# A change to a kernel

A Trainium2 kernel in Tile for eight cores. Each change is traced through the code before it is run; then its result is given, and at the end why.

## The inputs

From the reference program:

~~~python
D_MODEL = 2048
BATCH = 1
SEQ = 256
DEPTH = 1
CHUNK = 64
EPS = 1e-6
M_HEADS = 8
M_QK_DIM = 128
M_V_DIM = D_MODEL // M_HEADS
M_CONV = 4
M_QK = M_HEADS * M_QK_DIM
M_V = M_HEADS * M_V_DIM
A_HEADS = 32
A_KV_HEADS = 4
A_HEAD_DIM = D_MODEL // A_HEADS
A_Q = A_HEADS * A_HEAD_DIM
A_KV = A_KV_HEADS * A_HEAD_DIM
WINDOW = 128
WINDOW_CHUNKS = WINDOW // CHUNK
P_HEADS = 8
P_KEYS = 128
P_EXPERTS = P_KEYS * P_KEYS
P_TOPK = 16
P_QDIM = 256
P_HALF = P_QDIM // 2
P_TOKEN_BLOCK = 128
IN_SPLITS = (M_QK, M_QK, M_V, M_V, M_HEADS, M_HEADS, A_Q, A_KV, A_KV, D_MODEL, D_MODEL)
N_IN = M_QK * 2 + M_V * 2 + M_HEADS * 2 + A_Q + A_KV * 2 + D_MODEL * 2
kernel_name = "hybrid_mlstm_swa_sink_peer_block"
_drawn_inputs = setup_float32
def setup_float32(seed: int = 0) -> dict:
    key = jax.random.key(0)
    ks = jax.random.split(key, 20)
    f32 = jnp.float32
    L = DEPTH
    def nrm(k, shape, scale):
        return jax.random.normal(k, shape, f32) * scale
    return {
        'x': jax.random.normal(ks[0], (BATCH, SEQ, D_MODEL), f32),
        'norm1_w': 1.0 + nrm(ks[1], (L, D_MODEL), 0.02),
        'w_in': nrm(ks[2], (L, D_MODEL, N_IN), D_MODEL ** -0.5),
        'conv_w': nrm(ks[3], (L, M_CONV, 2 * M_QK), M_CONV ** -0.5),
        'b_igate': nrm(ks[4], (L, M_HEADS), 0.1),
        'b_fgate': 3.0 + 3.0 * jax.random.uniform(ks[5], (L, M_HEADS), f32),
        'mlstm_norm_w': 1.0 + nrm(ks[6], (L, M_V_DIM), 0.02),
        'q_norm_w': 1.0 + nrm(ks[7], (L, A_HEAD_DIM), 0.02),
        'k_norm_w': 1.0 + nrm(ks[8], (L, A_HEAD_DIM), 0.02),
        'sinks': nrm(ks[9], (L, A_HEADS), 0.5),
        'w_proj_m': nrm(ks[10], (L, M_V, D_MODEL), M_V ** -0.5),
        'w_proj_a': nrm(ks[11], (L, A_Q, D_MODEL), A_Q ** -0.5),
        'w_out': nrm(ks[12], (L, D_MODEL, D_MODEL), D_MODEL ** -0.5),
        'norm2_w': 1.0 + nrm(ks[13], (L, D_MODEL), 0.02),
        'w_peer_q': nrm(ks[14], (L, D_MODEL, P_HEADS * P_QDIM), D_MODEL ** -0.5),
        'sub_keys': nrm(ks[15], (L, 2, P_KEYS, P_HALF), P_HALF ** -0.5),
        'expert_u': nrm(ks[16], (L, P_EXPERTS, D_MODEL), D_MODEL ** -0.5),
        'expert_v': nrm(ks[17], (L, P_EXPERTS, D_MODEL), P_HEADS ** -0.5),
    }
def setup_float32(seed=0):
    import zlib
    import numpy as np
    out = dict(_drawn_inputs(seed))
    spreads = {}
    factors = {'b_igate': 64.0,
     'mlstm_norm_w': 10.242,
     'q_norm_w': 8.0,
     'k_norm_w': 7.537,
     'sinks': 8.0,
     'norm2_w': 8.895}
    for name, (base, spread) in spreads.items():
        noise = np.random.default_rng([zlib.crc32(name.encode()), seed]).standard_normal(out[name].shape)
        drawn = base * np.exp(spread * noise) if base else spread * noise
        out[name] = __import__('jax').numpy.asarray(drawn.astype(out[name].dtype))
    for name, factor in factors.items():
        out[name] = (out[name] * factor).astype(out[name].dtype)
    return out
def setup_inputs():
    return {k: jnp.asarray(v).astype(jnp.bfloat16) for k, v in setup_float32(0).items()}
~~~

## The kernel

This version passes the check below. Parts that the changes do not touch are left out, as marked.

~~~python
from contextlib import ExitStack
from concourse import mybir
import concourse.bass as bass
ACT = mybir.ActivationFunctionType
ALU = mybir.AluOpType
AX = mybir.AxisListType
BF = mybir.dt.bfloat16
HF = mybir.dt.float16
F32 = mybir.dt.float32
U16 = mybir.dt.uint16
GROUPS = [list(range(8))]
EPS = 1e-6
KB = 1024
# ... lines 14 to 25 left out
def kernel(tc, ins, outs):
    nc = tc.nc
    V, A, PE, PL, SP = nc.vector, nc.scalar, nc.tensor, nc.gpsimd, nc.sync
    out = outs[0]
    es = ExitStack()
    big = es.enter_context(tc.sbuf_pool(name="big", bufs=1))
    cst = es.enter_context(tc.sbuf_pool(name="cst", bufs=1))
    ptr = es.enter_context(tc.psum_pool(name="ptr", bufs=2))
    pmm = es.enter_context(tc.psum_pool(name="pmm", bufs=6))
    def at(shape, dt, kb, name):
        return big.tile(shape, dt, name=name, offset=int(kb * KB))
    cur = {"scr": 35 * KB}
    def scr(shape, dt, name, zone="scr"):
        n = 1
        for d in shape[1:]:
            n *= d
        n *= 4 if dt == F32 else 2
        n = (n + 31) // 32 * 32
        o = cur[zone]
        cur[zone] = o + n
        return big.tile(shape, dt, name=name, offset=o)
    def mm(name="mm", shape=(128, 512), dt=F32):
        return pmm.tile(list(shape), dt, name=name, tag="mm")
    def trt(shape, name="tr", dt=HF):
        return ptr.tile(list(shape), dt, name=name, tag="tr")
    ET = mybir.EngineType
    SYNC = mybir.DependencyInfo(mybir.DependencyClass.Sync, mybir.DependencyReason.DATA)
    def after(inst, dep):
        tc.add_manual_dep(getattr(inst, "ins", inst), getattr(dep, "ins", dep).name, SYNC, reason="load order")
        return inst
    pid = nc.partition_id()
    es.enter_context(tc.manual_schedule(engines={ET.PE, ET.Activation, ET.DVE, ET.SP, ET.Pool}))
    uT = [at([128, 8, 4, 32, 2], BF, 4 * j, f"uT{j}") for j in range(16)]
    us = {}
    wqk = at([128, 16, 256], BF, 64, "wqk")
    wvm = at([128, 16, 256], BF, 72, "wvm")
    wom = at([128, 16, 256], BF, 80, "wom")
    wqa = at([128, 16, 256], BF, 88, "wqa")
    wkv = at([128, 16, 128], BF, 96, "wkv")
# ... lines 65 to 75 stand in the diff
    onesf = cst.tile([128, 128], F32, name="onesf")
    tri = scr([128, 128], F32, "tri")
    mbig = scr([128, 128], BF, "mbig")
    io2 = cst.tile([128, 128, 2], HF, name="io2")
    io16 = cst.tile([128, 16], HF, name="io16")
    epst = cst.tile([128, 1], F32, name="epst")
    stg = scr([16, 128], BF, "stg")
    stgb = scr([16, 128], BF, "stgb")
    smol = cst.tile([128, 6], BF, name="smol")
    skn = scr([128, 2, 128], BF, "skn")
    zer = scr([128, 128], BF, "zer")
    V.memset(ident[:], 0.0)
    V.memset(zer[:], 0.0)
    V.memset(stgb[:], 0.0)
    V.memset(epst[:], EPS)
    V.memset(onesf[:], 1.0)
    V.memset(mbig[:], 0.0)
    xin = ins["x"][0].rearrange("(b p) d -> p b d", p=128)
    win = ins["w_in"][0].rearrange("(k p) c -> p k c", p=128)
# ... lines 95 to 104 stand in the diff
                        in_=us[j][:, 4 * h:4 * h + 4, :].bitcast(F32).rearrange("p g (b x) -> p g b x", x=32))
    SP.dma_start(out=xt[:, 0, :], in_=xin[:, 0, :])
    SP.dma_start(out=xt[:, 1, :], in_=xin[:, 1, :])
    A.preload_act_table_set("natural_log_exp_and_others")
    A.dma_start(out=stg[:], in_=ins["norm1_w"][0].rearrange("(k p) -> k p", p=128))
    A.dma_start(out=stgb[4:12, :], in_=ins["conv_w"][0].rearrange("j (a c) -> j a c", a=2)[:, :, bass.ds(pid * 128, 128)])
    A.dma_start(out=stgb[12:13, 0:64], in_=ins["q_norm_w"][0:1, :])
    A.dma_start(out=stgb[13:14, 0:64], in_=ins["k_norm_w"][0:1, :])
    PL.affine_select(out=ident[:], in_=ident[:], pattern=[[-1, 128]], compare_op=ALU.not_equal, fill=1.0, base=0, channel_multiplier=1)
    PL.dma_start(out=smol[:, 0:1], in_=ins["b_igate"][0].partition_broadcast(128))
    PL.dma_start(out=smol[:, 1:2], in_=ins["b_fgate"][0].partition_broadcast(128))
    PL.dma_start(out=smol[:, 2:6], in_=ins["sinks"][0].partition_broadcast(128))
# ... lines 117 to 124 stand in the diff
    SP.dma_start(out=wqk[:, :, 0:128], in_=win[:, :, bass.ds(pid * 128, 128)])
    SP.dma_start(out=wqk[:, :, 128:256], in_=win[:, :, bass.ds(pid * 128 + 1024, 128)])
    SP.dma_start(out=wvm[:], in_=win[:, :, bass.ds(pid * 256 + 2048, 256)])
    SP.dma_start(out=wom[:], in_=win[:, :, bass.ds(pid * 256 + 4096, 256)])
    SP.dma_start(out=wg[1][:], in_=win[:, :, bass.ds(pid * 256 + 10768, 256)])
    SP.dma_start(out=wg[0][:], in_=win[:, :, bass.ds(pid * 256 + 8720, 256)])
# ... lines 131 to 137 stand in the diff
    PL.affine_select(out=mbig[:], in_=mbig[:], pattern=[[1, 128]], compare_op=ALU.is_ge, fill=1e30, base=0, channel_multiplier=-1)
    PL.iota(io2[:], pattern=[[1, 128], [0, 2]], base=0, channel_multiplier=0, allow_small_or_imprecise_dtypes=True)
    PL.iota(io16[:], pattern=[[1, 16]], base=0, channel_multiplier=0, allow_small_or_imprecise_dtypes=True)
    dmy = cst.tile([128, 8], F32, name="dmy")
    ss = cst.tile([128, 2, 2], F32, name="ss")
# ... lines 143 to 181 stand in the diff
        for k in range(16):
            PE.matmul(o, lhsT=xnT[:, k, lo:lo + n], rhs=w[:, k, :], start=(k == 0), stop=(k == 15))
    def trn(o, w, c0):
        for k in range(16):
            PE.matmul(o, lhsT=w[:, k, c0:c0 + 128], rhs=xnT[:, k, :], start=(k == 0), stop=(k == 15))
    class Exchange:
        def __init__(self, *dsts):
# ... lines 189 to 225 stand in the diff
    PE.matmul(Fp[:, 1:2], lhsT=tri[:], rhs=lf[:, 1:2], start=False, stop=True)
    Fs = cst.tile([128, 2], F32, name="Fs")
# ... lines 228 to 237 stand in the diff
    vt2 = trt([128, 16], "vt2", BF)
    PE.transpose(vt2[:], stgb[:], ident[0:16, 0:16])
    V.tensor_copy(vec[:, 16:32], vt2[:])
    n2p = trt([128, 2, 2], "n2p", BF)
    for m in range(2):
        PE.transpose(n2p[:, m, 0:1], n2row[:].rearrange("o (q m) -> o m q", m=2)[:, m, :], ident[0:1, 0:1])
    V.tensor_copy(vec[:, 16:18], n2p[:, :, 0])
    kqs = cst.tile([64, 1], F32, name="kqs")
    V.scalar_tensor_tensor(out=kqs[:], in0=vec[0:64, 28:29], scalar=0.125, in1=vec[0:64, 29:30], op0=ALU.mult, op1=ALU.mult)
    mln = cst.tile([128, 2], F32, name="mln")
    V.tensor_scalar(out=mln[:], in0=vec[:, 18:20], scalar1=0.5, scalar2=None, op0=ALU.mult)
    cdg = at([128, 8, 128], BF, 176.5, "cdg")
    for j in range(8):
        V.tensor_scalar(out=cdg[:, j, :], in0=ident[:], scalar1=vec[:, 20 + 2 * (j % 4) + j // 4:21 + 2 * (j % 4) + j // 4], scalar2=None, op0=ALU.mult)
# ... lines 252 to 258 stand in the diff
    mrow = scr([1, 256], F32, "mrow")
    V.tensor_tensor_scan(out=mrow[:], data0=arow[:], data1=arow[:], initial=0.0, op0=ALU.max, op1=ALU.max)
    kn = scr([128, 2, 64], HF, "kn")
    for b in range(2):
        V.tensor_scalar(out=kn[:, b, :], in0=kv[:, b * 128:b * 128 + 64], scalar1=n10[:, 8 + b:9 + b], scalar2=None, op0=ALU.mult)
# ... lines 264 to 273 stand in the diff
    PE.matmul(Mb[:, 128:256], lhsT=onesf[0:1, :], rhs=mrow[:, 128:256], start=True, stop=True)
    PE.matmul(Mb[:, 256:384], lhsT=onesf[0:1, :], rhs=mrow[:, 128:256], start=True, stop=False)
    PE.matmul(Mb[:, 256:384], lhsT=ident[:], rhs=mbig[:], start=False, stop=True)
    for b in range(2):
        PE.matmul(Mb[:, 384 + b:385 + b], lhsT=mrow[:, b * 128:b * 128 + 128], rhs=onesf[0:1, 0:1], start=True, stop=True)
    kt = trt([64, 256], "kt")
    for b in range(2):
        PE.transpose(kt[:, b * 128:b * 128 + 128], kn[:, b, :], idh[:])
    kTa = scr([64, 256], HF, "kTa")
    V.tensor_scalar(out=kTa[:], in0=kt[:], scalar1=kqs[:], scalar2=None, op0=ALU.mult)
    qt = trt([64, 4, 256], "qt")
    for h in range(4):
        for b in range(2):
            PE.transpose(qt[:, h, b * 128:b * 128 + 128], qn[:, b * 4 + h, :], idh[:])
    qTa = scr([64, 4, 256], HF, "qTa")
    V.tensor_copy(qTa[:], qt[:])
    flo = cst.tile([128, 2], F32, name="flo")
    V.scalar_tensor_tensor(out=flo[:], in0=Mb[:, 384:386], scalar=-1.0, in1=Fs[:], op0=ALU.mult, op1=ALU.subtract)
    V.tensor_scalar(out=flo[:], in0=flo[:], scalar1=20.0, scalar2=None, op0=ALU.min)
    A.activation(flo[:], flo[:], ACT.Exp)
# ... lines 294 to 303 stand in the diff
        L = Lp[:].rearrange("p (h s) -> p h s", h=4)
        for h in range(4):
            if b == 0:
                PE.matmul(L[:, h, :], lhsT=qTa[:, h, 0:128], rhs=kTa[:, 0:128], start=True, stop=True)
            else:
                PE.matmul(L[0:64, h, :], lhsT=qTa[:, h, 128:192], rhs=kTa[:, 64:192], start=True, stop=True)
# ... lines 310 to 312 left out
        mx = scr([128, 4], F32, f"mx{b}")
        V.tensor_reduce(out=mx[:], in_=L, axis=AX.X, op=ALU.max)
        V.tensor_tensor(out=mx[:], in0=mx[:], in1=smol[:, 2:6], op=ALU.max)
        se = scr([128, 4], F32, f"se{b}")
        V.tensor_tensor(out=se[:], in0=smol[:, 2:6], in1=mx[:], op=ALU.subtract)
        V.tensor_scalar(out=mx[:], in0=mx[:], scalar1=-1.0, scalar2=None, op0=ALU.mult)
        pe = scr([128, 4, 128], HF, f"pe{b}")
        zz = scr([128, 4], F32, f"zz{b}")
        for h in range(4):
# ... lines 322 to 331 stand in the diff
            PE.matmul(cv[:, a * 256:a * 256 + 256], lhsT=cdg[:, 4 * a + j, :], rhs=cin[:, a, j:j + 256], start=(j == 0), stop=(j == 3))
    th = scr([128, 512], F32, "th")
    A.activation(th[:], cv[:], ACT.Tanh, scale=0.5)
    for b in range(2):
        pe, zz, se = pes[b]
        V.tensor_tensor(out=zz[:], in0=zz[:], in1=se[:], op=ALU.add)
        V.reciprocal(zz[:], zz[:])
        for h in range(4):
            V.tensor_scalar(out=pe[:, h, :], in0=pe[:, h, :], scalar1=zz[:, h:h + 1], scalar2=None, op0=ALU.mult)
    qkT = scr([128, 512], HF, "qkT")
    V.scalar_tensor_tensor(out=qkT[:], in0=th[:], scalar=1.0, in1=cv[:], op0=ALU.add, op1=ALU.mult)
    nat(vp[:, 256:512], wvm, 128)
    hT = [scr([128, 512], HF, "hmT"), scr([128, 512], HF, "haT")]
    pTs = []
    for b in range(2):
        pe = pes[b][0]
        pt = trt([128, 4, 128], "pt")
        for h in range(4):
            PE.transpose(pt[:, h, :], pe[:, h, :], idh[:])
# ... lines 351 to 357 stand in the diff
        pT = pTs[b]
        Op = mm("Op")
        O = Op[:].rearrange("p (h t) -> p h t", h=4)
        if b == 0:
            PE.matmul(Op[:], lhsT=vd[:, 0, :, :], rhs=pT[:], start=True, stop=True)
        else:
            PE.matmul(O[:, :, 0:64], lhsT=vd[:, 1, :, :], rhs=pT[:, :, 0:64], start=True, stop=True)
            PE.matmul(O[:, :, 64:128], lhsT=vd[:, 2, :, :], rhs=pT[:, :, 64:128], start=True, stop=True)
        for e in range(2):
# ... lines 367 to 375 stand in the diff
    PT = scr([128, 384], HF, "PT")
# ... lines 377 to 383 stand in the diff
    nps = []
    for b in range(2):
        np_ = mm("np_")
        nps.append(np_)
        PE.matmul(np_[:, 0:257], lhsT=PT[:, b * 128:b * 128 + 128], rhs=vau[:, 0, :], start=True, stop=(b == 0))
        if b == 1:
            PE.matmul(np_[:, 0:257], lhsT=PT[:, 256:384], rhs=vau[:, 1, :], start=False, stop=True)
        j3 = scr([128, 256], BF, f"j3{b}")
        A.activation(j3[:], np_[:, 0:256], ACT.Square, scale=1.0 / 16, accum_out=st4[:, b, 0:1])
        V.tensor_copy(st4[:, b, 1:2], np_[:, 256:257])
    V.scalar_tensor_tensor(out=st4[:, :, 1:2], in0=st4[:, :, 1:2], scalar=-1.0, in1=st4[:, :, 1:2], op0=ALU.mult, op1=ALU.max)
    V.tensor_tensor(out=st4[:, :, 1:2], in0=st4[:, :, 1:2], in1=flo[:].unsqueeze(2), op=ALU.max)
    V.scalar_tensor_tensor(out=st4[:, :, 2:3], in0=st4[:, :, 1:2], scalar=EPS, in1=st4[:, :, 1:2], op0=ALU.mult, op1=ALU.mult)
    V.scalar_tensor_tensor(out=st4[:, :, 2:3], in0=st4[:, :, 2:3], scalar=1e-18, in1=st4[:, :, 0:1], op0=ALU.max, op1=ALU.add)
    A.preload_act_table_set("natural_log_exp_and_others")
    A.activation(st4[:, :, 3:4], st4[:, :, 2:3], ACT.Ln)
    A.activation(st4[:, :, 3:4], st4[:, :, 3:4], ACT.Exp, scale=-0.5)
    for b in range(2):
        V.scalar_tensor_tensor(out=hn[:, b * 256:b * 256 + 256], in0=nps[b][:, 0:256], scalar=st4[:, b, 3:4], in1=so[:, b * 256:b * 256 + 256], op0=ALU.mult, op1=ALU.mult)
    sg = [None, None]
    def gate(z, mid=None):
        gg = mm("gg")
        trn(gg[:, 0:256], wg[z], 0)
        if mid:
# ... lines 408 to 414 stand in the diff
        ht = trt([128, 2, 256], "ht")
        for j in range(2):
            for b in range(2):
                PE.transpose(ht[:, j, b * 128:b * 128 + 128], hn[:, b * 256 + j * 128:b * 256 + j * 128 + 128], idh[:])
        for j in range(2):
# ... lines 420 to 428 stand in the diff
    st_ = trt([128, 2, 128], "st_", BF)
    for c in range(2):
        PE.transpose(st_[:, c, :], skn[:, c, :], ident[:])
    V.tensor_copy(skT[:], st_[:])
    wo = at([128, 16, 256], BF, 64, "wo")
    wpq = at([128, 16, 256], BF, 72, "wpq")
    def woload(a):
        return SP.dma_start(out=wo[:, :, 64 * a:64 * a + 64], in_=kp(ins["w_out"][0])[:, :, bass.ds(pid * 64 + 512 * a, 64)])
# ... lines 437 to 449 stand in the diff
        for m in range(2):
            zp = mm("zp", (128, 256))
            c = slice(m * 256, m * 256 + 256)
            for k in range(16):
                PE.matmul(zp[:], lhsT=wpj[z][:, k, m * 128:m * 128 + 128],
                          rhs=hall[z][:, k // 2, (k % 2) * 256:(k % 2) * 256 + 256], start=(k == 0), stop=(k == 15))
# ... lines 456 to 465 stand in the diff
        return SP.dma_start(out=vt_[j][:], in_=vin[:, j, :])
    msg = [cst.tile([128, 256], BF, name=f"msg{m}") for m in range(2)]
    sso = cst.tile([128, 2], F32, name="sso")
    x2s = at([128, 512], F32, 168.5, "x2s")
    x2b = at([128, 512], BF, 172.5, "x2b")
    xps = [mm("xp", (128, 256)) for m in range(2)]
    for j in range(2):
        for m in range(2):
            xp = xps[m]
            if j == 0:
                for b in range(2):
                    PE.matmul(xp[:, b * 128:b * 128 + 128], lhsT=xown[:, b, :].rearrange("p (q m) -> p m q", m=2)[:, m, :], rhs=ident[:], start=(b == 0), stop=False)
            for r in range(8):
                PE.matmul(xp[:], lhsT=wo[:, 2 * r + j, :].rearrange("p (q m) -> p m q", m=2)[:, m, :], rhs=yall[j][:, r, :], start=False, stop=(j == 1 and r == 7))
    sp2 = mm("sp2")
    for m in range(2):
# ... lines 482 to 496 stand in the diff
        after(d[0], hist[-n])
        hist.append(d[-1])
    for j in (1, 2):
        metered(uload, j)
    for m in range(2):
        A.copy(x2b[:, m * 256:m * 256 + 256], xps[m][:])
    x2r = cst.tile([128, 2, 256], BF, name="x2r")
    xrt = trt([128, 2, 256], "xrt", BF)
    for m in range(2):
        for b in range(2):
            PE.transpose(xrt[:, b, m * 128:m * 128 + 128], x2b[:, m * 256 + b * 128:m * 256 + b * 128 + 128], ident[:])
    A.copy(x2r[:].rearrange("p b (q m) -> p b m q", m=2), xrt[:].rearrange("p b (m q) -> p b m q", m=2))
    ssx = cst.tile([128, 2], F32, name="ssx")
    V.tensor_reduce(out=ssx[:], in_=ssr[:].rearrange("p r b -> p b r"), axis=AX.X, op=ALU.add)
    rs2 = cst.tile([128, 2], F32, name="rs2")
    A.activation(rs2[:], ssx[:], ACT.Ln, scale=1.0 / 2048, bias=epst[:])
    A.activation(rs2[:], rs2[:], ACT.Exp, scale=-0.5)
    dgs = []
    for b in range(2):
        dg = at([128, 128], F32, 173.5 + 0.5 * b, f"dg{b}")
        V.tensor_scalar(out=dg[:], in0=identf[:], scalar1=rs2[:, b:b + 1], scalar2=None, op0=ALU.mult)
        dgs.append(dg)
    qqs = [mm("qq", (128, 256)) for m in range(2)]
    rp = mm("rp")
    rb = cst.tile([128, 256], BF, name="rb")
    for j in range(2):
        for m in range(2):
            if (j, m) == (0, 1):
                for b in range(2):
                    PE.matmul(rp[:, b * 128:b * 128 + 128], lhsT=onesf[:], rhs=dgs[b][:], start=True, stop=True)
                V.tensor_copy(rb[:], rp[:, 0:256])
            for r in range(8):
                PE.matmul(qqs[m][:], lhsT=wpq[:, 2 * r + j, m * 128:m * 128 + 128], rhs=xall[j][:, r, :], start=(j == 0 and r == 0), stop=(j == 1 and r == 7))
    qf = at([128, 512], F32, 170.5, "qf")
    for m in range(2):
        A.copy(qf[:, m * 256:m * 256 + 256], qqs[m][:])
    xs = at([128, 16, 256], HF, 136, "xs")
    for j in range(2):
        for q in range(2):
            V.tensor_tensor(out=xs[:].rearrange("p (r j) t -> p j r t", j=2)[:, j, 4 * q:4 * q + 4, :], in0=xall[j][:, 4 * q:4 * q + 4, :],
                            in1=rb[:].unsqueeze(1).to_broadcast([128, 4, 256]), op=ALU.mult)
    sc = mm("sc")
    for b in range(2):
        for c in range(2):
# ... lines 541 to 548 stand in the diff
    bst = cst.tile([128, 2, 16], F32, name="bst")
    pos = cst.tile([128, 2, 16], U16, name="pos")
    pab = cst.tile([128, 2, 2, 16], U16, name="pab")
    pabf = cst.tile([128, 2, 2, 16], HF, name="pabf")
    msg2 = [cst.tile([128, 3, 16], HF, name=f"msg2{b}") for b in range(2)]
    def topk(b):
# ... lines 555 to 563 left out
        V.tensor_tensor(out=cd[:], in0=v16[:, b, 0, :].unsqueeze(2).to_broadcast([128, 16, 16]), in1=v16[:, b, 1, :].unsqueeze(1).to_broadcast([128, 16, 16]), op=ALU.add)
# ... lines 565 to 577 left out
        V.scalar_tensor_tensor(out=nm[:], in0=bst[:, b, 0:1], scalar=-1.0, in1=rs2[:, b:b + 1], op0=ALU.mult, op1=ALU.mult)
        ge = cst.tile([128, 16], F32, name=f"ge{b}")
        gz = cst.tile([128, 1], F32, name=f"gz{b}")
        A.activation(ge[:], bst[:, b, :], ACT.Exp, scale=rs2[:, b:b + 1], bias=nm[:], accum_out=gz[:])
        A.preload_act_table_set("gelu_and_others")
        V.tensor_scalar(out=pab[:, b, 0, :], in0=pos[:, b, :], scalar1=4, scalar2=None, op0=ALU.logical_shift_right)
        V.tensor_scalar(out=pab[:, b, 1, :], in0=pos[:, b, :], scalar1=15, scalar2=None, op0=ALU.bitwise_and)
        V.tensor_copy(pabf[:, b, :, :], pab[:, b, :, :])
        eq = at([128, 2, 16, 16], HF, 134 + b, f"eq{b}")
        V.tensor_tensor(out=eq[:], in0=pabf[:, b, :, :].unsqueeze(3).to_broadcast([128, 2, 16, 16]),
                        in1=io16[:].unsqueeze(1).unsqueeze(1).to_broadcast([128, 2, 16, 16]), op=ALU.is_equal)
        V.tensor_tensor(out=eq[:], in0=eq[:], in1=l16[:, b, :, :].unsqueeze(2).to_broadcast([128, 2, 16, 16]), op=ALU.mult)
        with nc.allow_low_precision("integers below 128 are exact in float16"):
# ... lines 591 to 601 stand in the diff
    O1 = [at([128, 64, 16, 2], HF, 128 + 4 * b, f"O1_{b}") for b in range(2)]
    idx = [cst.tile([128, 3, 128], HF, name=f"idx{b}") for b in range(2)]
    pend = {}
    def upair(jp):
        up = mm("up")
# ... lines 607 to 615 left out
    def routea(b):
        irs[b] = cst.tile([128, 3, 8, 16], HF, name=f"ir{b}")
        A.copy(irs[b][:], iall[b][:].rearrange("p r (g k) -> p g r k", k=16))
    def routeb(b):
        ir = irs[b]
        it = trt([128, 3, 128], "it")
        for q in range(3):
            PE.transpose(it[:, q, :], ir[:, q, :, :].rearrange("p r k -> p (r k)"), idh[:])
        A.copy(idx[b][:], it[:])
    def oneh1(b):
        V.tensor_tensor(out=O1[b][:], in0=idx[b][:, 0, :].rearrange("p (a b) -> p a b", b=2).unsqueeze(2).to_broadcast([128, 64, 16, 2]),
                        in1=io1[:].unsqueeze(1).to_broadcast([128, 64, 16, 2]), op=ALU.is_equal)
        V.tensor_tensor(out=O1[b][:], in0=O1[b][:], in1=idx[b][:, 2, :].rearrange("p (a b) -> p a b", b=2).unsqueeze(2).to_broadcast([128, 64, 16, 2]), op=ALU.mult)
    def onehot(g):
        b, t0 = g // 4, (g % 4) * 32
        O2 = at([128, 16, 128, 2], HF, 168.5 + 8 * (g % 3), f"O2_{g}")
        V.tensor_tensor(out=O2[:], in0=idx[b][:, 1, t0:t0 + 32].rearrange("p (a b) -> p a b", b=2).unsqueeze(2).to_broadcast([128, 16, 128, 2]),
                        in1=io2[:].unsqueeze(1).to_broadcast([128, 16, 128, 2]), op=ALU.is_equal)
        pend[g] = O2
    def gmat(g):
        b, t0 = g // 4, (g % 4) * 32
        Gp = mm("Gp")
        for t in range(32):
            PE.matmul(Gp[:, t * 16:t * 16 + 16], lhsT=pend[g][:, t // 2, :, t % 2], rhs=O1[b][:, (t0 + t) // 2, :, t % 2], start=True, stop=True)
        A.copy(Gs[b][:, :, t0:t0 + 32], Gp[:].rearrange("p (t i) -> p i t", i=16))
    def pmul(b, c):
        V.tensor_tensor(out=P[b][:, 4 * c:4 * c + 4, :], in0=Gs[b][:, 4 * c:4 * c + 4, :], in1=GA[:, 4 * c:4 * c + 4, b * 128:b * 128 + 128], op=ALU.mult)
    metered(uload, 3)
    ut(1)
    metered(uload, 4)
    upair(0)
    ut(2)
    metered(vload, 0)
    metered(uload, 5)
# ... lines 650 to 654 left out
    ut(3)
    metered(uload, 6)
# ... lines 657 to 659 left out
    ut(4)
# ... lines 661 to 665 left out
    ut(5)
# ... lines 667 to 674 left out
    metered(uload, 7)
# ... lines 676 to 681 left out
    ut(6)
    for j in range(13, 16):
        metered(vload, j, 2)
    for c in range(3):
        pmul(0, c)
    upair(6)
    gelu(6)
# ... lines 689 to 718 stand in the diff
    for e in range(7):
        vpart(e)
    topk(1)
    ut(7)
    routea(1)
# ... lines 724 to 730 left out
    for g in range(5, 8):
        onehot(g)
        if g < 7:
            vpart(2 * g - 3)
            vpart(2 * g - 2)
# ... lines 736 to 758 stand in the diff
~~~

## The check

Each version is built for the chip and then run in the instruction-level simulator with its race detector on. The run must end, and the outputs must be finite and agree with the reference within bounds. A version can fail by a data race, a semaphore race, a deadlock, NaN or inf, wrong values, a read of memory that it has not written, or a refusal by the build. The simulator fills memory that was never written with NaN and refuses most reads of bytes that still belong to an earlier tile. Tile gives a tile its slot at its first write; tiles of one tag take their slots in the order in which the code first writes them, while other ready work may be reordered; a deadlock over slots is found when the kernel is built.

## Change 1, to the kernel above

~~~diff
--- before.py
+++ after.py
@@ -65,11 +65,10 @@
     wif = at([128, 16, 16], BF, 100, "wif")
     wg = [at([128, 16, 256], BF, 100.5, "wgm"), at([128, 16, 256], BF, 108.5, "wga")]
     xt = at([128, 2, 2048], BF, 128, "xt")
-    xnT = at([128, 16, 256], HF, 136, "xnT")
+    xnT = at([128, 16, 256], BF, 136, "xnT")
     hall = [at([128, 8, 512], HF, 144, "hmall"), at([128, 8, 512], HF, 152, "haall")]
     wpj = [at([128, 16, 256], BF, 160, "wpm"), at([128, 16, 256], BF, 168.5, "wpa")]
     xown = cst.tile([128, 2, 256], BF, name="xown")
-    xh = xt[:].bitcast(HF)
     ident = cst.tile([128, 128], BF, name="ident")
     idh = cst.tile([128, 128], HF, name="idh")
     identf = cst.tile([128, 128], F32, name="identf")
@@ -95,10 +94,11 @@
     kp = lambda ap: ap.rearrange("(k p) c -> p k c", p=128)
     uin = ins["expert_u"][0].rearrange("(j p) d -> p j d", p=128)
     vin = ins["expert_v"][0].rearrange("(j p) d -> p j d", p=128)
-    def uload(j):
-        us[j] = at([128, 8, 512], BF, (117, 184.5, 176.5, 117, 184.5, 176.5, 117, 176.5)[j], f"us{j}")
+    def uload(j, aa=range(4)):
+        if j not in us:
+            us[j] = at([128, 8, 512], BF, (117, 184.5, 176.5, 117, 184.5, 176.5, 117, 176.5)[j], f"us{j}")
         src = ins["expert_u"][0][256 * j:256 * j + 256, :].rearrange("(g y) (a d) -> a y g d", y=32, a=4)
-        return [SP.dma_start(out=us[j][32 * a:32 * a + 32, :, :], in_=src[a]) for a in range(4)]
+        return [SP.dma_start(out=us[j][32 * a:32 * a + 32, :, :], in_=src[a]) for a in aa]
     def ut(j):
         for h in range(2):
             V.transpose(out=uT[2 * j + h][:].rearrange("p b g y m -> p g b (y m)").bitcast(F32),
@@ -117,8 +117,8 @@
     n2row = scr([1, 256], BF, "n2row")
     PL.dma_start(out=n2row[:].rearrange("o (a c) -> o a c", a=4), in_=ins["norm2_w"].rearrange("o (a r c) -> o a r c", a=4, r=8)[:, :, bass.ds(pid, 1), :].rearrange("o a r c -> o a (r c)"))
     PL.dma_start(out=stgb[2:4, :], in_=ins["mlstm_norm_w"][0].rearrange("(k p) -> k p", p=128))
+    SP.dma_start(out=wqa[:], in_=win[:, :, bass.ds(pid * 256 + 6160, 256)])
     SP.dma_start(out=wif[:], in_=win[:, :, 6144:6160])
-    SP.dma_start(out=wqa[:], in_=win[:, :, bass.ds(pid * 256 + 6160, 256)])
     kvh = pid // 2
     SP.dma_start(out=wkv[:, :, 0:64], in_=win[:, :, bass.ds(kvh * 64 + 8208, 64)])
     SP.dma_start(out=wkv[:, :, 64:128], in_=win[:, :, bass.ds(kvh * 64 + 8464, 64)])
@@ -131,7 +131,6 @@
     SP.dma_start(out=skn[:], in_=ins["sub_keys"][0].rearrange("c k h -> k c h"))
     for b in range(2):
         SP.dma_start(out=xown[:, b, :].rearrange("p (a c) -> p a c", a=4), in_=xin[:, b, :].rearrange("p (a r c) -> p a r c", a=4, r=8)[:, :, bass.ds(pid, 1), :].rearrange("p a r c -> p a (r c)"))
-    uload(0)
     SP.dma_start(out=wpj[1][:], in_=kp(ins["w_proj_a"][0]))
     SP.dma_start(out=wpj[0][:], in_=kp(ins["w_proj_m"][0]))
     PL.affine_select(out=tri[:], in_=onesf[:], pattern=[[1, 128]], compare_op=ALU.is_ge, fill=0.0, base=0, channel_multiplier=-1)
@@ -143,39 +142,46 @@
     sst = cst.tile([128, 2], F32, name="sst")
     lg = cst.tile([128, 2], F32, name="lg")
     rs1 = cst.tile([128, 2], F32, name="rs1")
-    jnk = at([128, 1024], BF, 178.5, "jnk")
-    jnk2 = at([128, 1024], BF, 60, "jnk2")
     V.tensor_copy(idh[:], ident[:])
-    jnk3 = at([128, 1024], BF, 62, "jnk3")
-    for b in range(2):
-        A.activation(jnk[:], xt[:, b, 0:1024], ACT.Square, accum_out=ss[:, b, 0:1])
-        V.scalar_tensor_tensor(out=(jnk2, jnk3)[b][:], in0=xt[:, b, 1024:2048], scalar=1.0, in1=xt[:, b, 1024:2048], op0=ALU.mult, op1=ALU.mult, accum_out=ss[:, b, 1:2])
-        V.tensor_tensor(out=sst[:, b:b + 1], in0=ss[:, b, 0:1], in1=ss[:, b, 1:2], op=ALU.add)
-        A.activation(lg[:, b:b + 1], sst[:, b:b + 1], ACT.Ln, scale=1.0 / 2048, bias=epst[:])
-        A.activation(rs1[:, b:b + 1], lg[:, b:b + 1], ACT.Exp, scale=-0.5)
-    for b in range(2):
-        V.tensor_scalar(out=xh[:, b, :], in0=xt[:, b, :], scalar1=rs1[:, b:b + 1], scalar2=None, op0=ALU.mult)
+    jnk = [[at([128, 1024], BF, 178.5 + 2 * b, f"jnk{b}") for b in range(2)], [at([128, 1024], BF, 182.5 + 2 * b, f"jnl{b}") for b in range(2)]]
+    def sumsq(b):
+        A.activation(jnk[0][b][:], xt[:, b, 0:1024], ACT.Square, accum_out=ss[:, b, 0:1])
+        V.scalar_tensor_tensor(out=jnk[1][b][:], in0=xt[:, b, 1024:2048], scalar=1.0, in1=xt[:, b, 1024:2048], op0=ALU.mult, op1=ALU.mult, accum_out=ss[:, b, 1:2])
     wu = mm("wu")
-    NW = 44
-    for i in range(NW):
-        PE.matmul(wu[:, 0:128], lhsT=ident[:], rhs=(ident if i == 0 else zer)[:], start=(i == 0), stop=(i == NW - 1))
-    vt = trt([128, 16], "vt", BF)
-    PE.transpose(vt[:], stg[:], ident[0:16, 0:16])
+    NW = (28, 14)
+    def warm(i0, i1):
+        for i in range(i0, i1):
+            PE.matmul(wu[:, 0:128], lhsT=ident[:], rhs=(ident if i == 0 else zer)[:], start=(i == 0), stop=(i == sum(NW) - 1))
+    warm(0, NW[0])
     vec = cst.tile([128, 32], F32, name="vec")
-    V.tensor_copy(vec[:, 0:16], vt[:])
-    for q in range(8):
-        t = trt([128, 2, 256], "xtr")
-        for kk in range(2):
-            k = 2 * q + kk
-            for b in range(2):
-                PE.transpose(t[:, kk, b * 128:b * 128 + 128], xh[:, b, k * 128:k * 128 + 128], idh[:])
-        for kk in range(2):
-            k = 2 * q + kk
-            if q not in (1, 3, 6):
-                V.tensor_scalar(out=xnT[:, k, :], in0=t[:, kk, :], scalar1=vec[:, k:k + 1], scalar2=None, op0=ALU.mult)
+    xts = [mm("xtr", (128, 4, 256), BF) for q in range(4)]
+    sumsq(0)
+    for b in range(2):
+        for q in range(4):
+            for kk in range(4):
+                PE.transpose(xts[q][:, kk, b * 128:b * 128 + 128], xt[:, b, (4 * q + kk) * 128:(4 * q + kk) * 128 + 128], ident[:])
+        if b == 0:
+            vt = trt([128, 16], "vt", BF)
+            PE.transpose(vt[:], stg[:], ident[0:16, 0:16])
+            V.tensor_copy(vec[:, 0:16], vt[:])
+    for q in range(4):
+        for kk in range(4):
+            k = 4 * q + kk
+            if q in (0, 2):
+                V.tensor_scalar(out=xnT[:, k, :], in0=xts[q][:, kk, :], scalar1=vec[:, k:k + 1], scalar2=None, op0=ALU.mult)
             else:
-                A.mul(xnT[:, k, :], t[:, kk, :], vec[:, k:k + 1])
+                A.mul(xnT[:, k, :], xts[q][:, kk, :], vec[:, k:k + 1])
+    warm(NW[0], sum(NW))
+    sumsq(1)
     V.tensor_copy(identf[:], wu[:, 0:128])
+    V.tensor_tensor(out=sst[:], in0=ss[:, :, 0], in1=ss[:, :, 1], op=ALU.add)
+    A.activation(lg[:], sst[:], ACT.Ln, scale=1.0 / 2048, bias=epst[:])
+    A.activation(rs1[:], lg[:], ACT.Exp, scale=-0.5)
+    epsb = cst.tile([128, 2], F32, name="epsb")
+    hrs = cst.tile([128, 2], F32, name="hrs")
+    rs3 = cst.tile([128, 1], F32, name="rs3")
+    rbf = scr([128, 256], F32, "rbf")
+    dgx = scr([128, 2, 128], F32, "dgx")
     io1 = cst.tile([128, 16, 2], HF, name="io1")
     V.tensor_copy(io1[:], io2[:, bass.ds(pid * 16, 16), :])
     def nat(o, w, lo=0, n=128):
@@ -189,37 +195,66 @@
             self.dsts = dsts
             self.cm = tc.collective(replica_groups=GROUPS, shared_outs=list(dsts), sems=len(dsts))
             self.cc = self.cm.__enter__()
-            self.mark = PL.memset(dmy[:], 0.0)
             self.n = 0
-        def send(self, src, pat="R p f -> S p R f", a2a=False):
+            self.w = 0
+            self.inc = []
+        def trig(self, src, pat="R p f -> S p R f", a2a=False):
             i = self.n
             self.n += 1
-            r = self.cc.sems[i]
             kw = {"rearrange": pat} if a2a else {"repeat": pat}
-            inc = self.cc.remote_dma_broadcast_einops(self.dsts[i], src, remote_sem=r, **kw)
-            self.cc.wait_inc(r, inc, acquire=[self.dsts[i]])
-            if self.n == len(self.dsts):
+            self.inc.append(self.cc.remote_dma_broadcast_einops(self.dsts[i], src, remote_sem=self.cc.sems[i], **kw))
+            return PL.memset(dmy[:], 0.0)
+        def wait(self):
+            i = self.w
+            self.w += 1
+            self.cc.wait_inc(self.cc.sems[i], self.inc[i], acquire=[self.dsts[i]])
+            if self.w == len(self.dsts):
                 self.cm.__exit__(None, None, None)
+        def send(self, *a, **k):
+            m = self.trig(*a, **k)
+            self.wait()
+            return m
+    yall = [at([128, 8, 256], HF, 128 + 4 * m, f"yall{m}") for m in range(2)]
+    xall = [at([128, 8, 256], BF, 56 + 4 * m, f"xall{m}") for m in range(2)]
+    ssr = cst.tile([128, 8, 2], F32, name="ssr")
+    iall = [cst.tile([128, 8, 48], HF, name=f"iall{b}") for b in range(2)]
+    ex = Exchange(hall[1][:], hall[0][:], yall[0][:], yall[1][:], xall[0][:], xall[1][:], ssr[:], iall[0][:], iall[1][:])
+    qp = mm("qp")
+    for b in range(2):
+        nat(qp[:, b * 256:b * 256 + 256], wqa, b * 128)
+    sq = scr([128, 512], F32, "sq")
+    A.activation(sq[:], qp[:], ACT.Square)
+    n10 = cst.tile([128, 10], F32, name="n10")
+    V.tensor_reduce(out=n10[:, 0:8], in_=sq[:].rearrange("p (a d) -> p a d", d=64), axis=AX.X, op=ALU.add)
     gp = mm("gp")
     for b in range(2):
         nat(gp[:, b * 16:b * 16 + 16], wif, b * 128)
     gt = cst.tile([128, 2, 2], F32, name="gt")
+    V.tensor_scalar(out=epsb[:], in0=sst[:], scalar1=EPS / 2048, scalar2=EPS * EPS, op0=ALU.mult, op1=ALU.add)
+    V.tensor_scalar(out=hrs[:], in0=rs1[:], scalar1=0.5, scalar2=None, op0=ALU.mult)
+    gr = cst.tile([128, 2, 2], F32, name="gr")
     for j in range(2):
-        V.tensor_scalar(out=gt[:, j, :], in0=gp[:, 0:32].rearrange("p (b c) -> p b c", b=2)[:, :, bass.ds(pid + 8 * j, 1)].rearrange("p b c -> p (b c)"),
-                        scalar1=smol[:, j:j + 1], scalar2=None, op0=ALU.add)
+        V.tensor_tensor(out=gr[:, j, :], in0=gp[:, 0:32].rearrange("p (b c) -> p b c", b=2)[:, :, bass.ds(pid + 8 * j, 1)].rearrange("p b c -> p (b c)"),
+                        in1=rs1[:], op=ALU.mult)
+        V.tensor_scalar(out=gt[:, j, :], in0=gr[:, j, :], scalar1=smol[:, j:j + 1], scalar2=None, op0=ALU.add)
     fab = cst.tile([128, 2], F32, name="fab")
     V.scalar_tensor_tensor(out=fab[:], in0=gt[:, 1, :], scalar=-1.0, in1=gt[:, 1, :], op0=ALU.mult, op1=ALU.max)
     A.activation(fab[:], fab[:], ACT.Exp, scale=-1.0)
     A.activation(fab[:], fab[:], ACT.Ln, bias=1.0)
     lf = cst.tile([128, 2], F32, name="lf")
     V.scalar_tensor_tensor(out=lf[:], in0=gt[:, 1, :], scalar=0.0, in1=fab[:], op0=ALU.min, op1=ALU.subtract)
-    qp = mm("qp")
-    for b in range(2):
-        nat(qp[:, b * 256:b * 256 + 256], wqa, b * 128)
-    sq = scr([128, 512], F32, "sq")
-    A.activation(sq[:], qp[:], ACT.Square)
-    n10 = cst.tile([128, 10], F32, name="n10")
-    V.tensor_reduce(out=n10[:, 0:8], in_=sq[:].rearrange("p (a d) -> p a d", d=64), axis=AX.X, op=ALU.add)
+    kv = mm("kv")
+    for b in range(2):
+        nat(kv[:, b * 128:b * 128 + 128], wkv, b * 128)
+    nat(kv[:, 256:320], wkv[:, :, 64:128], 64)
+    rp1 = mm("rp1")
+    PE.matmul(rp1[0:64, 256:257], lhsT=identf[:, 64:128], rhs=rs1[:, 0:1], start=True, stop=True)
+    PE.matmul(rp1[64:128, 256:257], lhsT=identf[:, 0:64], rhs=rs1[:, 1:2], start=True, stop=True)
+    for b in range(2):
+        V.tensor_scalar(out=dgx[:, b, :], in0=identf[:], scalar1=rs1[:, b:b + 1], scalar2=None, op0=ALU.mult)
+        PE.matmul(rp1[:, b * 128:b * 128 + 128], lhsT=onesf[:], rhs=dgx[:, b, :], start=True, stop=True)
+    V.tensor_copy(rs3[:], rp1[:, 256:257])
+    V.tensor_copy(rbf[:], rp1[:, 0:256])
     Fp = mm("Fp")
     PE.matmul(Fp[:, 0:1], lhsT=tri[:], rhs=lf[:, 0:1], start=True, stop=True)
     PE.matmul(Fp[:, 1:2], lhsT=onesf[:], rhs=lf[:, 0:1], start=True, stop=False)
@@ -228,10 +263,6 @@
     V.tensor_copy(Fs[:], Fp[:, 0:2])
     av = cst.tile([128, 2], F32, name="av")
     V.tensor_tensor(out=av[:], in0=gt[:, 0, :], in1=Fs[:], op=ALU.subtract)
-    kv = mm("kv")
-    for b in range(2):
-        nat(kv[:, b * 128:b * 128 + 128], wkv, b * 128)
-    nat(kv[:, 256:320], wkv[:, :, 64:128], 64)
     ar = mm("ar")
     for b in range(2):
         PE.transpose(ar[0:1, b * 128:b * 128 + 128], av[:, b:b + 1], identf[:])
@@ -252,7 +283,10 @@
     j4 = scr([128, 64], BF, "j4")
     for b in range(2):
         A.activation(j4[:], kv[:, b * 128:b * 128 + 64], ACT.Square, accum_out=n10[:, 8 + b:9 + b])
-    A.activation(n10[:], n10[:], ACT.Ln, scale=1.0 / 64, bias=epst[:])
+    V.scalar_tensor_tensor(out=n10[:, 0:8].rearrange("p (b h) -> p b h", b=2), in0=n10[:, 0:8].rearrange("p (b h) -> p b h", b=2), scalar=1.0 / 64,
+                           in1=epsb[:].unsqueeze(2).to_broadcast([128, 2, 4]), op0=ALU.mult, op1=ALU.add)
+    V.scalar_tensor_tensor(out=n10[:, 8:10], in0=n10[:, 8:10], scalar=1.0 / 64, in1=epsb[:], op0=ALU.mult, op1=ALU.add)
+    A.activation(n10[:], n10[:], ACT.Ln)
     A.activation(n10[:], n10[:], ACT.Exp, scale=-0.5)
     arow = scr([1, 256], F32, "arow")
     V.tensor_copy(arow[:], ar[0:1, 0:256])
@@ -264,10 +298,11 @@
     qn = scr([128, 8, 64], HF, "qn")
     V.tensor_tensor(out=qn[:], in0=qp[:].rearrange("p (a d) -> p a d", d=64), in1=n10[:, 0:8].unsqueeze(2).to_broadcast([128, 8, 64]), op=ALU.mult)
     vd = scr([128, 3, 2, 64], HF, "vd")
-    for j, c0 in ((0, 64), (1, 256), (2, 192)):
-        A.copy(vd[:, j, :, :], kv[:, c0:c0 + 64].unsqueeze(1).to_broadcast([128, 2, 64]))
+    for j, c0, rr in ((0, 64, rs1[:, 0:1]), (1, 256, rs3[:]), (2, 192, rs1[:, 1:2])):
+        A.mul(vd[:, j, :, :], kv[:, c0:c0 + 64].unsqueeze(1).to_broadcast([128, 2, 64]), rr)
     qk = mm("qk")
     trn(qk[:, 0:256], wqk, 0)
+    trn(qk[:, 256:512], wqk, 128)
     Mb = mm("Mb")
     PE.matmul(Mb[:, 0:128], lhsT=onesf[0:1, :], rhs=mrow[:, 0:128], start=True, stop=False)
     PE.matmul(Mb[:, 0:128], lhsT=ident[:], rhs=mbig[:], start=False, stop=True)
@@ -294,10 +329,13 @@
     DT = scr([128, 384], F32, "DT")
     A.activation(DT[:, 0:256], Mb[:, 0:256], ACT.Exp, scale=-1.0, bias=av[:, 0:1])
     A.activation(DT[:, 256:384], Mb[:, 256:384], ACT.Exp, scale=-1.0, bias=av[:, 1:2])
-    trn(qk[:, 256:512], wqk, 128)
     cin = scr([128, 2, 259], HF, "cin")
     V.memset(cin[:, :, 0:3], 0.0)
-    V.tensor_copy(cin[:, :, 3:259], qk[:].rearrange("p (a t) -> p a t", a=2))
+    V.tensor_tensor(out=cin[:, :, 3:259], in0=qk[:].rearrange("p (a t) -> p a t", a=2), in1=rbf[:].unsqueeze(1).to_broadcast([128, 2, 256]), op=ALU.mult)
+    vau = scr([128, 2, 257], HF, "vau")
+    V.memset(vau[:, :, 256:257], 1.0)
+    vp = mm("vp")
+    nat(vp[:, 0:256], wvm, 0)
     pes = []
     for b in range(2):
         Lp = mm("Lp")
@@ -322,10 +360,6 @@
             A.activation(pe[:, h, :], L[:, h, :], ACT.Exp, bias=mx[:, h:h + 1], accum_out=zz[:, h:h + 1])
         A.activation(se[:], se[:], ACT.Exp)
         pes.append((pe, zz, se))
-    vau = scr([128, 2, 257], HF, "vau")
-    V.memset(vau[:, :, 256:257], 1.0)
-    vp = mm("vp")
-    nat(vp[:, 0:256], wvm, 0)
     cv = mm("cv")
     for a in range(2):
         for j in range(4):
@@ -351,7 +385,8 @@
         pT = scr([128, 4, 128], HF, f"pT{b}")
         V.tensor_copy(pT[:], pt[:])
         pTs.append(pT)
-    A.copy(vau[:, :, 0:256], vp[:].rearrange("p (b c) -> p b c", b=2))
+    for b in range(2):
+        A.mul(vau[:, b, 0:256], vp[:, b * 256:b * 256 + 256], rs1[:, b:b + 1])
     op_ = mm("op")
     nat(op_[:, 0:256], wom, 0)
     for b in range(2):
@@ -367,9 +402,7 @@
             eng = V.tensor_copy if e else A.copy
             eng(hT[1][e * 64:e * 64 + 64, :].rearrange("p (j t) -> p j t", j=2)[:, :, b * 128:b * 128 + 128],
                 Op[e * 64:e * 64 + 64, :].rearrange("p (j e t) -> p j e t", j=2, e=2)[:, :, e, :])
-    x_ha = Exchange(hall[1][:])
-    x_ha.send(hT[1][:])
-    x_hm = Exchange(hall[0][:])
+    ex.send(hT[1][:])
     Sp = mm("Sp")
     PE.matmul(Sp[:, 0:256], lhsT=qkT[:, 256:384], rhs=qkT[:, 0:256], start=True, stop=True)
     PE.matmul(Sp[:, 256:384], lhsT=qkT[:, 384:512], rhs=qkT[:, 128:256], start=True, stop=True)
@@ -377,7 +410,8 @@
     V.scalar_tensor_tensor(out=PT[:], in0=Sp[:, 0:384], scalar=0.25 * 128 ** -0.5, in1=DT[:], op0=ALU.mult, op1=ALU.mult)
     nat(op_[:, 256:512], wom, 128)
     so = scr([128, 512], F32, "so")
-    A.activation(so[:], op_[:], ACT.Tanh, scale=0.5)
+    for b in range(2):
+        A.activation(so[:, b * 256:b * 256 + 256], op_[:, b * 256:b * 256 + 256], ACT.Tanh, scale=hrs[:, b:b + 1])
     V.tensor_scalar(out=so[:], in0=so[:], scalar1=1.0, scalar2=None, op0=ALU.add)
     hn = scr([128, 512], HF, "hn")
     st4 = cst.tile([128, 2, 4], F32, name="st4")
@@ -408,7 +442,8 @@
             mid()
         trn(gg[:, 256:512], wg[z], 128)
         s = at([128, 512], F32, 176.5 + 2 * z, f"sg{z}")
-        A.activation(s[:], gg[:], ACT.Tanh, scale=0.5)
+        V.tensor_tensor(out=s[:].rearrange("p (m t) -> p m t", m=2), in0=gg[:].rearrange("p (m t) -> p m t", m=2), in1=rbf[:].unsqueeze(1).to_broadcast([128, 2, 256]), op=ALU.mult)
+        A.activation(s[:], s[:], ACT.Tanh, scale=0.5)
         V.tensor_scalar(out=s[:], in0=s[:], scalar1=1.0, scalar2=0.5, op0=ALU.add, op1=ALU.mult)
         sg[z] = s
     def mid():
@@ -420,9 +455,7 @@
             V.tensor_scalar(out=hT[0][:, j * 256:j * 256 + 256], in0=ht[:, j, :], scalar1=mln[:, j:j + 1], scalar2=None, op0=ALU.mult)
     gate(1)
     mid()
-    x_hm.send(hT[0][:])
-    yall = [at([128, 8, 256], HF, 128 + 4 * m, f"yall{m}") for m in range(2)]
-    x_y = Exchange(yall[0][:], yall[1][:])
+    hm_mark = ex.send(hT[0][:])
     gate(0)
     A.preload_act_table_set("natural_log_exp_and_others")
     skT = cst.tile([128, 2, 128], F32, name="skT")
@@ -437,13 +470,13 @@
     def wpqload(a):
         src = ins["w_peer_q"][0].rearrange("(a r x m) c -> a x r (m c)", a=4, r=8, m=2)
         return SP.dma_start(out=wpq[32 * a:32 * a + 32, :, :].rearrange("x (r m) c -> x r (m c)", m=2), in_=src[a])
-    after(woload(0), x_hm.mark)
+    woload(0)
     woload(1)
-    after(woload(2), x_y.mark)
+    after(woload(2), hm_mark)
     woload(3)
     for a in range(4):
         wpqload(a)
-    ut(0)
+    uload(0, range(2))
     yT = [cst.tile([128, 256], HF, name=f"yT{m}") for m in range(2)]
     yb = [at([128, 512], F32, 180.5, "yb0"), at([128, 512], F32, 182.5, "yb1")]
     for z in (1, 0):
@@ -456,10 +489,8 @@
             V.tensor_tensor(out=yb[z][:, c], in0=zp[:], in1=sg[z][:, c], op=ALU.mult)
             if z == 0:
                 V.tensor_tensor(out=yT[m][:], in0=yb[0][:, c], in1=yb[1][:, c], op=ALU.add)
-                x_y.send(yT[m][:])
-    xall = [at([128, 8, 256], BF, 160 + 4 * m, f"xall{m}") for m in range(2)]
-    ssr = cst.tile([128, 8, 2], F32, name="ssr")
-    x_x = Exchange(xall[0][:], xall[1][:], ssr[:])
+                y_mark = ex.send(yT[m][:])
+    after(uload(0, range(2, 4))[0], y_mark)
     vt_ = [None] * 16
     def vload(j):
         vt_[j] = at([128, 2048], BF, 64 + 4 * j, f"v{j}")
@@ -482,15 +513,14 @@
         c = slice(m * 256, m * 256 + 256)
         V.tensor_scalar(out=msg[m][:], in0=xps[m][:], scalar1=vec[:, 16 + m:17 + m], scalar2=None, op0=ALU.mult)
         A.activation(x2s[:, c], xps[m][:], ACT.Square)
-        x_x.send(msg[m][:])
+        ex.send(msg[m][:])
     for b in range(2):
         for m in range(2):
             PE.matmul(sp2[:, b:b + 1], lhsT=x2s[:, m * 256 + b * 128:m * 256 + b * 128 + 128], rhs=onesf[:, 0:1], start=(m == 0), stop=(m == 1))
-    V.tensor_copy(sso[:], sp2[:, 0:2])
-    x_x.send(sso[:])
-    iall = [cst.tile([128, 8, 48], HF, name=f"iall{b}") for b in range(2)]
-    x_i = [Exchange(iall[0][:])]
-    hist = [x_i[0].mark] * 3
+    A.copy(sso[:], sp2[:, 0:2])
+    x_mark = ex.send(sso[:])
+    ut(0)
+    hist = [x_mark] * 3
     def metered(f, j, n=2):
         d = f(j)
         d = d if isinstance(d, list) else [d]
@@ -541,8 +571,7 @@
             PE.matmul(sc[:, b * 256 + c * 128:b * 256 + c * 128 + 128], lhsT=qf[:, c * 256 + b * 128:c * 256 + b * 128 + 128], rhs=skT[:, c, :], start=True, stop=True)
     sc1 = at([128, 256], F32, 125, "sc1")
     A.copy(sc1[:], sc[:, 256:512])
-    rcv = {(0, 0): cst.tile([128, 8, 64], BF, name="rcv00")}
-    x_r = []
+    rcv = {}
     v16 = cst.tile([128, 2, 2, 16], F32, name="v16")
     i16 = cst.tile([128, 2, 2, 16], U16, name="i16")
     l16 = cst.tile([128, 2, 2, 16], HF, name="l16")
@@ -591,11 +620,7 @@
             V.tensor_reduce(out=msg2[b][:, 0:2, :], in_=eq[:], axis=AX.X, op=ALU.add)
         V.reciprocal(gz[:], gz[:])
         V.tensor_scalar(out=msg2[b][:, 2, :], in0=ge[:], scalar1=gz[:], scalar2=None, op0=ALU.mult)
-        x_i[b].send(msg2[b][:].rearrange("p q k -> p (q k)"))
-        if b == 0:
-            x_i.append(Exchange(iall[1][:]))
-        else:
-            x_r.append(Exchange(rcv[0, 0][:]))
+        ex.send(msg2[b][:].rearrange("p q k -> p (q k)"))
     GA = at([128, 16, 256], HF, 144, "GA")
     P = [at([128, 16, 128], HF, 152 + 4 * b, f"P{b}") for b in range(2)]
     Gs = [at([128, 16, 128], HF, 160 + 4 * b, f"Gs{b}") for b in range(2)]
@@ -689,30 +714,27 @@
     fin = at([128, 2, 256], BF, 189.5, "fin")
     fall = at([128, 8, 256], BF, 136, "fall")
     oap = out[0].rearrange("(b p) (a r c) -> b a p r c", p=128, a=4, r=8)
-    def vchunk(b, i, more=None):
+    def vchunk(b, i):
         op2 = mm("op2")
         for n, e in enumerate(range(16)):
             PE.matmul(op2[:], lhsT=P[b][:, e, :], rhs=vt_[e][:, i * 512:i * 512 + 512], start=(n == 0), stop=(n == 15))
-        vout(b, i, op2, more)
-    def vout(b, i, op2, more=None):
+        vout(b, i, op2)
+    def vout(b, i, op2):
         ev = at([128, 8, 64], BF, 184.5 + (b * 4 + i) % 4, f"ev{b}{i}")
         A.copy(ev[:], op2[:].rearrange("p (s c) -> p s c", s=8))
-        if (b, i) != (0, 0):
-            rcv[b, i] = at([128, 8, 64], BF, 160 + 4 * b + i, f"rcv{b}{i}")
-            x_r.append(Exchange(rcv[b, i][:], *([more[:]] if more else [])))
-        x_r[-1].send(ev[:], "R p S f -> S p R f", True)
+        fx.trig(ev[:], "R p S f -> S p R f", True)
     ops = []
     def vpart(e):
         for i in range(4):
             PE.matmul(ops[i][:], lhsT=P[0][:, e, :], rhs=vt_[e][:, i * 512:i * 512 + 512], start=(e == 0), stop=(e == 15))
     def vsum(b, i):
+        fx.wait()
         rc = rcv[b, i][:]
         fs = at([128, 64], F32, 188.5 + 0.25 * ((b * 4 + i) % 2), f"fs{b}{i}")
         V.tensor_reduce(out=fs[:], in_=rc.rearrange("p r c -> p c r"), axis=AX.X, op=ALU.add)
         V.tensor_tensor(out=fin[:, b, i * 64:i * 64 + 64], in0=fs[:], in1=x2r[:, b, i * 64:i * 64 + 64], op=ALU.add)
-    def emit(b, c0, c1):
-        f = at([128, 8, c1 - c0], BF, 140 + 4 * (c0 > 0), f"f{b}{c0}") if b else fall
-        Exchange(f[:]).send(fin[:, b, c0:c1])
+    def emit(b, c0, c1, f):
+        fx.send(fin[:, b, c0:c1])
         for a in range(c0 // 64, c1 // 64):
             SP.dma_start(out=oap[b, a], in_=f[:, :, a * 64 - c0:a * 64 - c0 + 64])
     ops += [mm("op2") for i in range(4)]
@@ -736,23 +758,25 @@
         gmat(g)
     for c in range(4):
         pmul(1, c)
+    rcv.update({(b, i): at([128, 8, 64], BF, 160 + 4 * b + i, f"rcv{b}{i}") for b in range(2) for i in range(4)})
+    f10 = at([128, 8, 192], BF, 140, "f10")
+    f13 = at([128, 8, 64], BF, 144, "f13")
+    fx = Exchange(*[rcv[0, i][:] for i in range(4)], fall[:], *[rcv[1, i][:] for i in range(3)], f10[:], rcv[1, 3][:], f13[:])
     for e in range(11, 16):
         vpart(e)
     for i in range(4):
         vout(0, i, ops[i])
-    vchunk(1, 0)
     for i in range(4):
         vsum(0, i)
-    emit(0, 0, 256)
+    emit(0, 0, 256, fall)
+    vchunk(1, 0)
+    vsum(1, 0)
     vchunk(1, 1)
-    vsum(1, 0)
+    vsum(1, 1)
     vchunk(1, 2)
-    vsum(1, 1)
     vsum(1, 2)
-    emit(1, 0, 192)
-    f3 = at([128, 8, 64], BF, 144, "f3")
-    vchunk(1, 3, f3)
+    emit(1, 0, 192, f10)
+    vchunk(1, 3)
     vsum(1, 3)
-    x_r[-1].send(fin[:, 1, 192:256])
-    SP.dma_start(out=oap[1, 3], in_=f3[:])
+    emit(1, 192, 256, f13)
     es.close()
~~~

### Trace

1. The diff, in order.
- xnT becomes BF; the `xh` alias goes.
- `uload` takes a subset of parts; the early `uload(0)` is dropped; wqa loads before wif.
- Prologue: raw x is transposed into four `xtr` tiles (tag mm); the jnk tiles move to 178.5..186.5 KB; warm-up is split 28+14; rs1 is computed later; epsb, hrs, rs3 are new in cst; rbf and dgx are new in scr.
- `Exchange` splits into trig and wait. One `ex` opens early over hall, yall, xall, ssr and iall; xall moves from 160 to 56 KB.
- qp and gp swap; rp1 is new (tag mm); rs1 is applied later in gr, vd, cin, vau, so and the gates.
- vp moves ahead of Lp; the load marks change; `ut(0)` moves.
- The tail uses one `fx` with 11 destinations.

2. PSUM slots, six under tag mm. First writes run wu, xtr0..3, qp: six banks. gp is seventh and can take wu's bank, last read by `V.tensor_copy(identf[:], wu[:, 0:128])`, earlier in the code. kv, rp1, Fp and ar can take the xtr banks, whose readers fill xnT before qp. qk can follow qp's last reader, qn. vp can follow kv's readers; Lp0 and Lp1 can follow rp1 and Fp. Op1, around the twentieth, can take vp's bank, whose `A.mul` readers are printed before it. An xtr tile is 4*256*2 = 2048 bytes, one bank. No cycle.

3. Does splitting the warm-up lose wu's sum? i=0 has start, i=41 has stop, and the transposes between go to other banks. The Trainium skill says `first_mm` clears only the bank it writes in, so identf still receives the identity.

4. Scaling. q of token t in block b lacks rs1[b]. The wanted factor on raw q is (mean + EPS/rs²)^-0.5, and EPS/rs² = sst*EPS/2048 + EPS², which is epsb. n10[:,0:8] is viewed as (b h), matching a = 4b+h; columns 8:10 take epsb[b]. For vd j=1 the rows are tokens 64..191: `identf[:, 64:128]` puts rs1[64+m,0] on rows 0..63, and `identf[:, 0:64]` puts rs1[m,1] on rows 64..127. `onesf` times dgx broadcasts rs1 along columns into rbf, used for cin and the gates; vau and so use b. The values agree.

5. Operands. The bf16 transposes have input, identity and output in BF. `gr` reads one PSUM input, gp; the gate multiply reads gg in PSUM and rbf in SBUF, within the one-PSUM-input rule of the Trainium skill. rs3 and rbf are copied from rp1 before use. Legal.

6. Exchange counts. ex has nine destinations; the sends run hT[1], hT[0], yT0, yT1, msg0, msg1, sso, msg2[0], msg2[1], and the ninth wait exits, inside topk(1). fx: trigs 0..3 are vout, waits 0..3 are vsum, 4 is fall, 5..7 are rcv[1,0..2], 8 is f10, 9 is rcv[1,3], 10 is f13. Each send matches its destination and semaphore. The fx destinations sit over xs, GA and Gs, whose printed uses precede fx, and later tiles (184.5 KB up) miss them. Closed.

7. What else occupies the ex destinations before their sends? hall 144..160 is its own. yall 128..136 covers xt, whose readers all precede ex. xall is 8*256*2 = 4096 bytes per tile: 57344..65536. The scr zone starts at 35*1024 = 35840 and must be added up:
- tri 512, mbig 256, stg 256, stgb 256, skn 512, zer 256, n2row 512: 2560.
- rbf 1024, dgx 1024, sq 2048, j4 128: 6784.
- arow 1024, mrow 1024, kn 256, qn 1024, vd 768: 10880.
- kTa 512, qTa 2048, DT 1536, cin 1056, vau 1056: 17088.
- mx, se and zz 192, pe 2048: 19328. th 2048: 21376.
- qkT 1024: 22400. hT 2048, pT 2048, PT 768: 27264.
- so 2048, hn 1024, j3 1024: 31360.

8. So qkT spans 57216..58240 and enters xall[0] at 57344. The hT tiles span 58240..60288, and pT, PT and so follow inside xall. hn, at 65152..66176, crosses xall[1]'s end; j3 ends at 67200, inside wqk and later wo. Any scr tile in unseen lines would only push these up.

9. Is the overlap with wqk harmful? wqk's last readers are the two `trn(qk...)` calls, before hn is written. woload(0) then waits for hn and j3, read or written ahead of it. An ordering, no cycle.

10. Is the overlap with xall harmful? Through data alone, a peer's xall write is late: it needs this core's yT, which needs hall, which needs hT and hn. That chain would put remote bytes after the scratch reads. The slot order is a separate question. `tc.collective(..., shared_outs=list(dsts), ...)` offers xall to the peers at `__enter__`, before qkT, so the collective must hold those bytes from there. In the old code each Exchange was opened only after the last use of what lay under its destinations: xall at 160 opened after wpm's last matmul. Moving xall off 160 fits a claim at opening, since wpm is still to be read then.

11. Under that claim: qkT's write (`V.scalar_tensor_tensor(out=qkT[:]...`) needs xall[0] released. Its release follows its readers, the qqs matmuls and xs. Those need the msg sends, which need yall, which needs hT[0], then hn, then the np_ matmuls, PT and Sp, and Sp reads qkT. The loop closes: qkT waits for xall, xall waits for qkT. It holds on every schedule, and hT[1] in the same range repeats it.

12. The other reading is that xall's slot starts at `remote_dma_broadcast_einops` or at the `acquire` wait. Then the scratch is finished and step 10's chain protects it. The printed lines do not show the collective's inside, so some chance stays.

13. Remaining loads: `uload(0, range(2))` and `range(2, 4)` fill all four parts of us0 at 117..125 before `ut(0)`; y_mark and x_mark are Pool memsets issued before the waits of their sends. No loop there.

14. Weighing: arithmetic, banks and semaphore counts hold. The one serious fault is early-shared xall lying over scratch tiles first written afterwards. With the claim at opening it is a certain cycle over memory, which should be found while the kernel is built. The forecast is a deadlock, with a pass if the slot is taken only at the send.

Verdict before the run: it deadlocks (chance of passing: 32 in 100).

### Result

The version deadlocked.

~~~text
concourse.bass_interp.DeadlockException: Deadlock detected!
Tile qkT_680 (needed by I-681, InstTensorScalarPtr from kernel.py::376) is waiting for a slot of tag 'offset=57216 bytes=1024 bufs=1 align_bytes=32' of pool 'big' (bufs=1); live tiles on the bytes of that tag's free slots: xall0_329.
If tiles on the same bytes must be live at the same time, give one of them other bytes, for example with offset= or a larger ring window.
Core 0, ins I-706, InstTensorCopy from kernel.py::386 deadlocked waiting for instruction I-681, InstTensorScalarPtr from kernel.py::376 to start in instruction I-706
Core 0, ins I-713, InstTensorCopy from kernel.py::386 deadlocked waiting for instruction I-706, InstTensorCopy from kernel.py::386 to start in instruction I-713
Core 0, ins I-734, InstMatmult from kernel.py::397 deadlocked waiting for instruction I-706, InstTensorCopy from kernel.py::386 to complete in instruction I-734
Core 0, ins I-735, InstTensorCopy from kernel.py::403 deadlocked waiting for instruction I-734, InstMatmult from kernel.py::397 to complete in instruction I-735
Core 0, ins I-736, InstTensorCopy from kernel.py::403 deadlocked waiting for instruction I-735, InstTensorCopy from kernel.py::403 to complete in instruction I-736
Core 0, ins I-736, InstTensorCopy from kernel.py::403 deadlocked waiting for instruction I-734, InstMatmult from kernel.py::397 to complete in instruction I-736
Core 0, ins I-736, InstTensorCopy from kernel.py::403 deadlocked waiting for instruction I-713, InstTensorCopy from kernel.py::386 to start in instruction I-736
Core 0, ins I-738, InstMatmult from kernel.py::399 deadlocked waiting for instruction I-713, InstTensorCopy from kernel.py::386 to complete in instruction I-738
Core 0, ins I-738, InstMatmult from kernel.py::399 deadlocked waiting for instruction I-734, InstMatmult from kernel.py::397 to start in instruction I-738
Core 0, ins I-739, InstMatmult from kernel.py::400 deadlocked waiting for instruction I-713, InstTe
~~~

## Trying a fix

Step 11 found it: `qkT_680` asks for 57216..58240 while `xall0_329`, claimed at opening from 57344, is live. Moving `xall` to 56 is the fault. The repair uses 88..96 KB, free once `qp` has read `wqa`, and opens `ex` after those reads.

~~~diff
--- before.py
+++ after.py
@@ -216,11 +216,11 @@
             return m
     yall = [at([128, 8, 256], HF, 128 + 4 * m, f"yall{m}") for m in range(2)]
-    xall = [at([128, 8, 256], BF, 56 + 4 * m, f"xall{m}") for m in range(2)]
+    xall = [at([128, 8, 256], BF, 88 + 4 * m, f"xall{m}") for m in range(2)]
     ssr = cst.tile([128, 8, 2], F32, name="ssr")
     iall = [cst.tile([128, 8, 48], HF, name=f"iall{b}") for b in range(2)]
+    qp = mm("qp")
+    for b in range(2):
+        nat(qp[:, b * 256:b * 256 + 256], wqa, b * 128)
     ex = Exchange(hall[1][:], hall[0][:], yall[0][:], yall[1][:], xall[0][:], xall[1][:], ssr[:], iall[0][:], iall[1][:])
-    qp = mm("qp")
-    for b in range(2):
-        nat(qp[:, b * 256:b * 256 + 256], wqa, b * 128)
     sq = scr([128, 512], F32, "sq")
     A.activation(sq[:], qp[:], ACT.Square)
~~~

At 88..96 KB the only earlier tile is `wqa`, whose last reads now precede the opening; the next are v6 and v7, whose loads follow the reads of `xall` in `qqs` and `xs`. No scratch tile reaches that far. No bytes or counts are added. The main risk is that the long-open `ex` holds its destinations until the exit in `topk(1)`, which would block `eq0`, `GA` or v6; a hidden race is also possible. A pass is somewhat likelier. Chance of passing: 66 in 100.

The patched version passed the check.

The run confirms that the patch, with `xall` at 88 KB, breaks the cycle and that the feared hold until the exit in `topk(1)` stops nothing in the simulator; the patched version was not run on a chip. The patch cures the fault. Opening `ex` after `qp` was not tested alone, so its need is unproven. The loads of v6 and v7 stand in left-out lines, so their order is not shown directly; every left-out line that follows the definition of `vload` comes after `xs` in the code.

## Why change 1 failed

Two tiles may not be live on the same bytes, and `tc.collective(..., shared_outs=list(dsts), ...)` claims its destinations when it is entered, as the live `xall` in the message shows: no send of `ex` comes before `qkT`. The write of `qkT` therefore waits for the release of `xall`, which itself depends on `qkT`. Before the change `xall` lay at 160 KB, clear of scratch, and `x_x` opened only after the last projection matmul had read `wpm`.

On a chip. The build stops while the instructions are being ordered, so no program exists and nothing reaches a chip.

The trace in hindsight. Steps 7, 8, 10 and 11 decided it, and they hold. The recount agrees: 35840 + 21376 = 57216, the offset in the message. The exact match shows that no left-out line adds scratch before `qkT`. Step 10 inferred from the constructor that the opening claims `xall`, and step 12 left open that the slot starts at the send; the message settles this for the opening. No second fault was named, and the patched version shows that the exchange counts, banks and arithmetic of steps 2 to 6 hold in the simulator.

To carry over. When a collective is opened earlier or its destinations are moved, add up the byte ranges of every tile first written after the opening, and check that none that leads to the destination's release lies under a destination.
